# A change to a kernel

A Trainium2 kernel in Tile for eight cores. Each change is traced through the code before it is run; then its result is given, and at the end why.

## The reference

~~~python
import math
import jax, jax.numpy as jnp
from jax import lax
import numpy as np
D_MODEL = 1024
BATCH = 1
SEQ = 2048
DEPTH = 1
HEAD_DIM = 64
A_Q_HEADS = 8
A_KV_HEADS = 2
A_GROUP = A_Q_HEADS // A_KV_HEADS
B_HEADS = 4
B_V_DIM = 2 * HEAD_DIM
A_Q = A_Q_HEADS * HEAD_DIM
A_KV = A_KV_HEADS * HEAD_DIM
B_QK = B_HEADS * 2 * HEAD_DIM
B_V = B_HEADS * B_V_DIM
MIX_WIDTH = A_Q + B_V
IN_WIDTH = A_Q + 2 * A_KV + 2 * B_QK + B_V
D_FF = 4 * D_MODEL
GRID_W = 64
ROPE_THETA = 10000.0
REL_BUCKETS = 32
REL_MAX_DIST = 128
Q_BLOCK = 128
EPS = 1e-6
kernel_name = "hymba_style_gqa_diffattn_encoder_layer"
def rmsnorm(x, g):
    xf = x.astype(jnp.float32)
    y = xf * lax.rsqrt(jnp.mean(xf * xf, axis=-1, keepdims=True) + EPS)
    return (y * g.astype(jnp.float32)).astype(x.dtype)
def axial_rope_tables(seq_len, dtype):
    rows = seq_len // GRID_W
    row = jnp.broadcast_to(jnp.arange(rows)[:, None], (rows, GRID_W)).reshape(-1).astype(jnp.float32)
    col = jnp.broadcast_to(jnp.arange(GRID_W)[None, :], (rows, GRID_W)).reshape(-1).astype(jnp.float32)
    half = HEAD_DIM // 2
    inv_freq = 1.0 / (ROPE_THETA ** (jnp.arange(0, half, 2, dtype=jnp.float32) / half))
    ang_r = row[:, None] * inv_freq[None, :]
    ang_c = col[:, None] * inv_freq[None, :]
    return tuple(t.astype(dtype) for t in (jnp.cos(ang_r), jnp.sin(ang_r), jnp.cos(ang_c), jnp.sin(ang_c)))
def rope_rotate(x, cos, sin):
    x1, x2 = jnp.split(x, 2, axis=-1)
    c = cos[None, :, None, :]
    s = sin[None, :, None, :]
    return jnp.concatenate([x1 * c - x2 * s, x2 * c + x1 * s], axis=-1)
def apply_axial_rope(x, tables):
    cr, sr, cc, sc = tables
    xr, xc = jnp.split(x, 2, axis=-1)
    return jnp.concatenate([rope_rotate(xr, cr, sr), rope_rotate(xc, cc, sc)], axis=-1)
def t5_bucket(rel):
    nb = REL_BUCKETS // 2
    max_exact = nb // 2
    ret = (rel > 0).astype(jnp.int32) * nb
    n = jnp.abs(rel)
    nf = jnp.maximum(n, 1).astype(jnp.float32)
    large = max_exact + (jnp.log(nf / max_exact) / math.log(REL_MAX_DIST / max_exact) * (nb - max_exact)).astype(jnp.int32)
    large = jnp.minimum(large, nb - 1)
    return ret + jnp.where(n < max_exact, n, large)
def gqa_axial_attention(q, k, v):
    B, S = q.shape[0], q.shape[1]
    nblk = S // Q_BLOCK
    scale = HEAD_DIM ** -0.5
    qb = q.reshape(B, nblk, Q_BLOCK, A_KV_HEADS, A_GROUP, HEAD_DIM).transpose(1, 0, 3, 4, 2, 5)
    kt = k.transpose(0, 2, 1, 3)
    vt = v.transpose(0, 2, 1, 3)
    def block(qblk):
        s = jnp.einsum('bkgqd,bksd->bkgqs', qblk, kt).astype(jnp.float32) * scale
        p = jax.nn.softmax(s, axis=-1)
        return jnp.einsum('bkgqs,bksd->bkgqd', p.astype(vt.dtype), vt)
    o = lax.map(block, qb)
    return o.transpose(1, 0, 4, 2, 3, 5).reshape(B, S, A_Q)
def differential_attention(q, k, v, lam, rel_bias):
    B, S = q.shape[0], q.shape[1]
    nblk = S // Q_BLOCK
    scale = HEAD_DIM ** -0.5
    qb = q.reshape(B, nblk, Q_BLOCK, B_HEADS, 2, HEAD_DIM).transpose(1, 0, 3, 4, 2, 5)
    kt = k.transpose(0, 2, 3, 1, 4)
    vt = v.transpose(0, 2, 1, 3)
    starts = jnp.arange(nblk, dtype=jnp.int32) * Q_BLOCK
    k_pos = jnp.arange(S, dtype=jnp.int32)
    lam32 = lam.astype(jnp.float32)
    def block(args):
        qblk, start = args
        q_pos = start + jnp.arange(Q_BLOCK, dtype=jnp.int32)
        bucket = t5_bucket(k_pos[None, :] - q_pos[:, None])
        bias = rel_bias[bucket].astype(jnp.float32).transpose(2, 0, 1)
        s = jnp.einsum('bhcqd,bhcsd->bhcqs', qblk, kt).astype(jnp.float32) * scale + bias[None, :, None]
        p = jax.nn.softmax(s, axis=-1)
        attn = p[:, :, 0] - lam32 * p[:, :, 1]
        return jnp.einsum('bhqs,bhse->bhqe', attn.astype(vt.dtype), vt)
    o = lax.map(block, (qb, starts))
    return o.transpose(1, 0, 3, 2, 4).reshape(B, S, B_HEADS, B_V_DIM)
def setup_float32(seed: int = 0) -> dict:
    key = jax.random.key(0)
    ks = jax.random.split(key, 20)
    f32 = jnp.float32
    nrm = lambda k, shape, s: jax.random.normal(k, shape, f32) * s
    return {
        "x": nrm(ks[0], (BATCH, SEQ, D_MODEL), 1.0),
        "attn_norm_g": 1.0 + nrm(ks[1], (DEPTH, D_MODEL), 0.05),
        "w_in": nrm(ks[2], (DEPTH, D_MODEL, IN_WIDTH), D_MODEL ** -0.5),
        "a_q_norm_g": 1.0 + nrm(ks[3], (DEPTH, HEAD_DIM), 0.05),
        "a_k_norm_g": 1.0 + nrm(ks[4], (DEPTH, HEAD_DIM), 0.05),
        "b_q_norm_g": 1.0 + nrm(ks[5], (DEPTH, HEAD_DIM), 0.05),
        "b_k_norm_g": 1.0 + nrm(ks[6], (DEPTH, HEAD_DIM), 0.05),
        "lambda_q1": nrm(ks[7], (DEPTH, HEAD_DIM), 0.1),
        "lambda_k1": nrm(ks[8], (DEPTH, HEAD_DIM), 0.1),
        "lambda_q2": nrm(ks[9], (DEPTH, HEAD_DIM), 0.1),
        "lambda_k2": nrm(ks[10], (DEPTH, HEAD_DIM), 0.1),
        "b_subln_g": 1.0 + nrm(ks[11], (DEPTH, B_V_DIM), 0.05),
        "rel_bias": nrm(ks[12], (REL_BUCKETS, B_HEADS), 0.5),
        "w_out": nrm(ks[13], (DEPTH, MIX_WIDTH, D_MODEL), MIX_WIDTH ** -0.5),
        "mlp_norm_g": 1.0 + nrm(ks[14], (DEPTH, D_MODEL), 0.05),
        "w_up": nrm(ks[15], (DEPTH, D_MODEL, D_FF), D_MODEL ** -0.5),
        "w_down": nrm(ks[16], (DEPTH, D_FF, D_MODEL), D_FF ** -0.5),
    }
def reference_float32(x, attn_norm_g, w_in, a_q_norm_g, a_k_norm_g, b_q_norm_g, b_k_norm_g,
              lambda_q1, lambda_k1, lambda_q2, lambda_k2, b_subln_g, rel_bias,
              w_out, mlp_norm_g, w_up, w_down):
    B, S, _ = x.shape
    rope_tables = axial_rope_tables(S, x.dtype)
    split_pts = np.cumsum([A_Q, A_KV, A_KV, B_QK, B_QK])[:].tolist()
    for l in range(DEPTH):
        h = rmsnorm(x, attn_norm_g[l])
        proj = jnp.einsum('bsd,de->bse', h, w_in[l])
        qa, ka, va, qb, kb, vb = jnp.split(proj, split_pts, axis=-1)
        qa = rmsnorm(qa.reshape(B, S, A_Q_HEADS, HEAD_DIM), a_q_norm_g[l])
        ka = rmsnorm(ka.reshape(B, S, A_KV_HEADS, HEAD_DIM), a_k_norm_g[l])
        qa = apply_axial_rope(qa, rope_tables).reshape(B, S, A_KV_HEADS, A_GROUP, HEAD_DIM)
        ka = apply_axial_rope(ka, rope_tables)
        va = va.reshape(B, S, A_KV_HEADS, HEAD_DIM)
        out_a = gqa_axial_attention(qa, ka, va)
        lambda_init = 0.8 - 0.6 * math.exp(-0.3 * l)
        lam = (jnp.exp(jnp.sum(lambda_q1[l].astype(jnp.float32) * lambda_k1[l].astype(jnp.float32)))
               - jnp.exp(jnp.sum(lambda_q2[l].astype(jnp.float32) * lambda_k2[l].astype(jnp.float32)))
               + lambda_init)
        qb = rmsnorm(qb.reshape(B, S, B_HEADS, 2, HEAD_DIM), b_q_norm_g[l])
        kb = rmsnorm(kb.reshape(B, S, B_HEADS, 2, HEAD_DIM), b_k_norm_g[l])
        vb = vb.reshape(B, S, B_HEADS, B_V_DIM)
        ob = differential_attention(qb, kb, vb, lam, rel_bias)
        out_b = (rmsnorm(ob, b_subln_g[l]) * (1.0 - lambda_init)).reshape(B, S, B_V)
        mixed = jnp.concatenate([out_a, out_b], axis=-1)
        x = x + jnp.einsum('bse,ed->bsd', mixed, w_out[l])
        h = rmsnorm(x, mlp_norm_g[l])
        u = jnp.einsum('bsd,df->bsf', h, w_up[l])
        u = jnp.square(jax.nn.relu(u))
        x = x + jnp.einsum('bsf,fd->bsd', u, w_down[l])
    return x
_drawn_inputs = setup_float32
def setup_float32(seed=0):
    import zlib
    import numpy as np
    out = dict(_drawn_inputs(seed))
    spreads = {}
    factors = {'a_q_norm_g': 8.0,
     'a_k_norm_g': 8.0,
     'lambda_k1': 23.44,
     'lambda_q2': 31.866,
     'lambda_k2': 53.156,
     'lambda_q1': 8.0}
    for name, (base, spread) in spreads.items():
        noise = np.random.default_rng([zlib.crc32(name.encode()), seed]).standard_normal(out[name].shape)
        drawn = base * np.exp(spread * noise) if base else spread * noise
        out[name] = __import__('jax').numpy.asarray(drawn.astype(out[name].dtype))
    for name, factor in factors.items():
        out[name] = (out[name] * factor).astype(out[name].dtype)
    return out
def setup_inputs():
    return {k: jnp.asarray(v).astype(jnp.bfloat16) for k, v in setup_float32(0).items()}
def reference(**inputs):
    out = reference_float32(**{k: v.astype(jnp.float32) for k, v in inputs.items()})
    return jax.tree.map(lambda v: v.astype(jnp.bfloat16), out)
~~~

## The kernel

This version passes the check below. Parts that the changes do not touch are left out, as marked.

~~~python
import math
from contextlib import ExitStack
import numpy as np
import ml_dtypes
import concourse.bass as bass
from concourse import mybir
F32 = mybir.dt.float32
BF = mybir.dt.bfloat16
FH = mybir.dt.float16
ACT = mybir.ActivationFunctionType
ALU = mybir.AluOpType
AX = mybir.AxisListType
EPS = 1e-6
LAMBDA_INIT = 0.8 - 0.6 * math.exp(0.0)
GROUPS = [list(range(8))]
LAG = 5
FIRST = 1
def input_shard_spec():
    return {"x": (None, ("core_a", "core_b", "hbm"), None)}
def _rope_tables():
    half = 32
    inv = (1.0 / (np.float32(10000.0) ** (np.arange(0, half, 2, dtype=np.float32) / np.float32(half)))).astype(np.float32)
    pos = np.arange(2048)
    ar = (pos // 64).astype(np.float32)[:, None] * inv[None, :]
    ac = (pos % 64).astype(np.float32)[:, None] * inv[None, :]
    cr, sr, cc, sc = np.cos(ar), np.sin(ar), np.cos(ac), np.sin(ac)
    c = np.concatenate([cr, cr, cc, cc], axis=1)
    s = np.concatenate([-sr, sr, -sc, sc], axis=1)
    return np.concatenate([c, s], axis=1).astype(np.float32)
def _bucket(rel):
    n = np.abs(rel)
    edges = np.array([12, 16, 23, 32, 46, 64, 91])
    large = 8 + (n[..., None] >= edges).sum(-1)
    return (rel > 0) * 16 + np.where(n < 8, n, np.minimum(large, 15))
# ... lines 35 to 50 left out
def _far_tables():
    t = np.zeros((8, 32, 2304), np.float32)
    for r in range(8):
        t[r, _bucket(np.arange(2304) - 256 * r - 255), np.arange(2304)] = 1.0
    return t.reshape(256, 2304).astype(ml_dtypes.bfloat16)
def _consts():
    c = np.zeros((128, 256), np.float32)
    c[:, 0:128] = np.eye(128)
    c[:, 128:256] = np.eye(128)[::-1]
    return c.astype(ml_dtypes.bfloat16)
def kernel(tc, ins, outs):
    nc = tc.nc
    out = outs[0]
    E_ = mybir.EngineType
    PE = E_.PE
# ... lines 66 to 71 left out
    onef_d = nc.inline_tensor(_far_tables(), name="bias_onehot_all")
    wf_d = nc.dram_tensor("bias_line_all", [4, 2304], BF)
    krow = np.zeros((2, 2, 2048), np.float16)
    krow[0, 0], krow[1, 1] = 64.0, 64.0
    krow_d = nc.inline_tensor(krow.reshape(2, 4096), name="k_rows")
    w_d = nc.dram_tensor("bias_line", [4, 1024], BF)
    es = ExitStack()
    P0 = es.enter_context(tc.sbuf_pool(name="P0", bufs=1))
    Ws = ExitStack()
    W = Ws.enter_context(tc.sbuf_pool(name="W", bufs=1, side="right"))
    KVs = ExitStack()
    KV = KVs.enter_context(tc.sbuf_pool(name="KV", bufs=1))
    INs = ExitStack()
    TM = INs.enter_context(tc.sbuf_pool(name="TM", bufs=1, side="right"))
    IN = INs.enter_context(tc.sbuf_pool(name="IN", bufs=1, side="right"))
    PS = es.enter_context(tc.psum_pool(name="PS", bufs=3))
    def b2(name, dt=F32):
        return PS.tile([128, 2, 512] if dt == F32 else [128, 2, 1024], dt, name=name, tag="b2")
    def po(name, dt=F32):
        return PS.tile([128, 2, 512] if dt == F32 else [128, 2, 1024], dt, name=name, tag="o", bufs=1)
    warm = P0.tile([128, 1], F32, name="warm")
    nc.vector.memset(warm[:], 1.0)
    wz = P0.tile([128, 512], BF, name="wz")
    nc.vector.memset(wz[:], 0.0)
    wps = b2("ps_warm")
    def warm_pe(n):
        for _ in range(n):
            nc.tensor.matmul(wps[:, 0, 0:96], lhsT=wz[:, 0:128], rhs=wz[:, 0:96], start=True, stop=True)
    qaug = KV.tile([128, 8, 256], FH, name="qaug")
    kaug = KV.tile([128, 2, 8, 256], FH, name="kaug")
    nc.vector.memset(kaug[64:128], 0.0)
    nc.vector.memset(qaug[64:128], 0.0)
    x_sb = P0.tile([128, 2, 1024], BF, name="x_sb")
    xv = ins["x"][0].rearrange("(t p) d -> p t d", p=128)
    w_in = ins["w_in"][0].rearrange("(c p) n -> p c n", p=128)
    cons = P0.tile([128, 256], BF, name="cons")
    w_kb, w_vb, w_qb = {}, {}, {}
    w_qb[1] = IN.tile([128, 8, 256], BF, name="w_qb1")
    gT = IN.tile([16, 128], BF, name="gT")
    w_kva = IN.tile([128, 8, 256], BF, name="w_kva")
    w_qa = IN.tile([128, 8, 512], BF, name="w_qa")
    for w, k, i in ((w_kb, "kb", 0), (w_vb, "vb", 0), (w_qb, "qb", 0), (w_kb, "kb", 1), (w_vb, "vb", 1)):
        w[i] = IN.tile([128, 8, 256], BF, name="w_%s%d" % (k, i))
    def load_half(w, i, c0):
        nc.sync.dma_start(out=w[i][:], in_=w_in[:, :, c0 + i * 256:c0 + (i + 1) * 256])
    rope = IN.tile([128, 2, 128], F32, name="rope")
    oneh = IN.tile([32, 1032], BF, name="oneh")
    gb = KV.tile([128, 2, 64], BF, name="gb")
    g2 = KV.tile([128, 2], BF, name="g2")
    lamv = KV.tile([128, 4, 64], BF, name="lamv")
    subg = KV.tile([128, 128], BF, name="subg")
    rb = KV.tile([32, 4], BF, name="rb")
    rbs = KV.tile([32, 4], BF, name="rbs")
    pro = ExitStack()
    two = ExitStack()
    two.enter_context(tc.manual_schedule(engines={E_.Pool, E_.PE}))
    pro.enter_context(tc.manual_schedule(engines={E_.SP, E_.Activation, E_.DVE}))
    warm_pe(74)
    nc.sync.dma_start(out=x_sb[:, 0, :], in_=xv[:, 0, :])
    nc.scalar.dma_start(out=x_sb[:, 1, :], in_=xv[:, 1, :])
    nc.gpsimd.dma_start(out=cons[:], in_=cons_d[:, :])
    nc.scalar.preload_act_table_set("natural_log_exp_and_others")
    nc.sync.dma_start(out=gT[0:8, :], in_=ins["attn_norm_g"][0].rearrange("(c p) -> c p", p=128))
    nc.sync.dma_start(out=gT[8:16, :], in_=ins["mlp_norm_g"][0].rearrange("(c p) -> c p", p=128))
    nc.sync.dma_start(out=w_kva[:], in_=w_in[:, :, 512:768])
    nc.gpsimd.dma_start(out=gb[:, 1, :], in_=ins["a_k_norm_g"][0].partition_broadcast(128))
    nc.gpsimd.dma_start(out=gb[:, 0, :], in_=ins["a_q_norm_g"][0].partition_broadcast(128))
    nc.gpsimd.dma_start(out=rb[:], in_=ins["rel_bias"][:, :])
    frow = IN.tile([128, 256], BF, name="frow")
    nc.gpsimd.dma_start(out=frow[:, 0:64], in_=ins["b_q_norm_g"][0].partition_broadcast(128))
    nc.gpsimd.dma_start(out=frow[:, 64:128], in_=ins["b_k_norm_g"][0].partition_broadcast(128))
    nc.gpsimd.dma_start(out=frow[:, 128:256], in_=ins["rel_bias"].rearrange("b h -> (b h)").partition_broadcast(128))
    pid_s = nc.sync.partition_id()
    nc.sync.dma_start(
        out=rope[:], in_=rope_d[bass.ds(pid_s * 256, 256), :].rearrange("(t p) c -> p t c", p=128)
    )
    nc.sync.dma_start(out=w_qa[:], in_=w_in[:, :, 0:512])
    nc.sync.dma_start(out=oneh[:], in_=oneh_d[bass.ds(pid_s * 32, 32), :])
    load_half(w_kb, 0, 1280)
    load_half(w_vb, 0, 1792)
    load_half(w_qb, 0, 768)
    nc.sync.dma_start(out=kaug[64:66].rearrange("p k s t -> p (k s t)"), in_=krow_d[:, :])
    for i, k in enumerate(["b_q_norm_g", "b_k_norm_g"]):
        for c in range(2):
            nc.sync.dma_start(out=g2[c * 64:(c + 1) * 64, i:i + 1], in_=ins[k][0].rearrange("(p o) -> p o", o=1))
    ident, anti = cons[:, 0:128], cons[:, 128:256]
    identh = P0.tile([128, 128], FH, name="identh")
    nc.vector.tensor_copy(out=identh[:], in_=ident)
    onesc = P0.tile([128, 1], BF, name="onesc")
    nc.vector.memset(onesc[:], 1.0)
    recvA = KV.tile([128, 8, 516], FH, name="recvA")
    recvBt = KV.tile([128, 2, 8, 1028], BF, name="recvBt")
    recvB = [recvBt[:, i] for i in range(2)]
    sendA = IN.tile([128, 516], FH, name="sendA")
    sendB = [(IN, KV)[i].tile([128, 1028], BF, name="sendB%d" % i) for i in range(2)]
    vA_s = sendA[:, 256:516].bitcast(BF).rearrange("p (t k e) -> p t k e", t=2, k=2)
    vB_s = [t[:, 512:1028].rearrange("p (t h e) -> p t h e", t=2, h=2) for t in sendB]
    nc.vector.memset(vA_s[:, :, :, 64:65], 1.0)
    for t in vB_s:
        nc.vector.memset(t[:, :, :, 128:129], 1.0)
    qpair = KV.tile([128, 4, 256], FH, name="qpair")
    qbT = KV.tile([128, 4, 256], BF, name="qbT")
    mpad = KV.tile([128, 2, 66], BF, name="mpad")
    mhalf = KV.tile([128, 16], F32, name="mhalf")
    nc.gpsimd.memset(mhalf[:], -0.5)
    nc.gpsimd.memset(mpad[:], 0.0)
    epsc = P0.tile([128, 1], F32, name="epsc")
    nc.vector.memset(epsc[:], EPS)
    def rsqrt_act(ms, n, pool, tag):
        a = pool.tile([128, n], F32, name="rsa", tag=tag)
        nc.scalar.activation(out=a[:], in_=ms, func=ACT.Ln, bias=epsc[:])
        nc.scalar.activation(out=a[:], in_=a[:], func=ACT.Exp, scale=-0.5)
        return a
    gcol = P0.tile([128, 16], F32, name="gcol")
    xT = IN.tile([128, 8, 256], FH, name="xT")
    ssx = TM.tile([128, 2], F32, name="x_ss")
    rx = []
    for tb in range(2):
        junk = TM.tile([128, 1024], BF, name="x_sq%d" % tb, tag="x_sq")
        nc.scalar.activation(
            out=junk[:], in_=x_sb[:, tb, :], func=ACT.Square, scale=1.0 / 32, accum_out=ssx[:, tb:tb + 1]
        )
        rx.append(rsqrt_act(ssx[:, tb:tb + 1], 1, TM, "x%d" % tb))
    dgs = []
    for tb in range(2):
        dg = TM.tile([128, 128], FH, name="dg%d" % tb)
        nc.vector.tensor_scalar(out=dg[:], in0=ident, scalar1=rx[tb][:], scalar2=None, op0=ALU.mult)
        dgs.append(dg)
    for tb in range(2):
        ps = b2("ps_x%d" % tb)
        for c in range(8):
            nc.tensor.matmul(
                ps[:, c // 4, (c % 4) * 128:(c % 4 + 1) * 128], lhsT=x_sb[:, tb, c * 128:(c + 1) * 128], rhs=dgs[tb][:],
                start=True, stop=True,
            )
        if tb == 0:
            pg = po("pg", BF)
            nc.tensor.transpose(pg[:, 0, 0:16], gT[:], ident[0:16, 0:16])
            nc.vector.tensor_copy(out=gcol[:], in_=pg[:, 0, 0:16])
        warm_pe(8 + 12 * tb)
        nc.vector.tensor_tensor(
            out=xT[:, 0:4, tb * 128:(tb + 1) * 128],
            in0=ps[:, 0, :].rearrange("p (c t) -> p c t", c=4),
            in1=gcol[:, 0:4].unsqueeze(2).to_broadcast([128, 4, 128]),
            op=ALU.mult,
        )
        for c in range(4, 8):
            nc.scalar.activation(
                out=xT[:, c, tb * 128:(tb + 1) * 128], in_=ps[:, 1, (c - 4) * 128:(c - 3) * 128], func=ACT.Copy,
                scale=gcol[:, c:c + 1],
            )
    ropeq = IN.tile([128, 2, 2, 64], FH, name="ropeq")
    ropek = IN.tile([128, 2, 2, 64], FH, name="ropek")
    def fold_rope(tab, gi, scl):
        g = gb[:, gi, :]
        gs = IN.tile([128, 2, 64], F32, name="gs%d" % gi)
        nc.vector.tensor_scalar(out=gs[:, 0, :], in0=g, scalar1=scl, scalar2=None, op0=ALU.mult)
        gv = g.rearrange("p (a b c) -> p a b c", a=2, b=2)
        gw = gs[:, 1, :].rearrange("p (a b c) -> p a b c", a=2, b=2)
        nc.vector.tensor_scalar(out=gw[:, :, 0, :], in0=gv[:, :, 1, :], scalar1=scl, scalar2=None, op0=ALU.mult)
        nc.vector.tensor_scalar(out=gw[:, :, 1, :], in0=gv[:, :, 0, :], scalar1=scl, scalar2=None, op0=ALU.mult)
        nc.vector.tensor_tensor(
            out=tab[:], in0=rope[:].rearrange("p t (a d) -> p t a d", a=2),
            in1=gs[:].unsqueeze(1).to_broadcast([128, 2, 2, 64]), op=ALU.mult
        )
    fold_rope(ropek, 1, 1.0)
    fb = IN.tile([128, 192], F32, name="fb")
    nc.vector.scalar_tensor_tensor(
        out=fb[:, 0:64], in0=frow[:, 0:64], scalar=8.0, in1=frow[:, 64:128], op0=ALU.mult, op1=ALU.mult
    )
    nc.vector.tensor_scalar(out=fb[:, 64:192], in0=frow[:, 128:256], scalar1=2.0, scalar2=None, op0=ALU.mult)
    nc.vector.scalar_tensor_tensor(out=fb[:], in0=fb[:], scalar=-1.0, in1=fb[:], op0=ALU.mult, op1=ALU.max)
    fm = IN.tile([128, 2], F32, name="fm")
    nc.vector.tensor_reduce(out=fm[:, 0:1], in_=fb[:, 0:64], axis=AX.X, op=ALU.max)
    nc.vector.tensor_reduce(out=fm[:, 1:2], in_=fb[:, 64:192], axis=AX.X, op=ALU.max)
    fi = P0.tile([1, 2], I32, name="fi")
    ff = KV.tile([128, 1], F32, name="ff")
    nc.vector.tensor_scalar(
        out=ff[:], in0=fm[:, 0:1], scalar1=fm[:, 1:2], scalar2=60.0, op0=ALU.add, op1=ALU.is_lt
# ... lines 251 to 253 left out
    def proj(w, n, name, ps=None, part=range(16)):
        if ps is None:
            ps = b2(name)
        for tb in range(2):
            for c in range(8):
                if tb * 8 + c not in part:
                    continue
                nc.tensor.matmul(
                    ps[:, tb, 0:n], lhsT=xT[:, c, tb * 128:(tb + 1) * 128], rhs=w[:, c, 0:n], start=(c == 0), stop=(c == 7)
                )
        return ps
    def hn_sq(src, n, name):
        sq = TM.tile([128, 2, n, 64], F32, name=name + "_sq", tag="sq%d" % n)
        nc.scalar.activation(out=sq[:], in_=src, func=ACT.Square, scale=0.125)
        return sq
    def hn_r(sq, n, name, eng=nc.vector):
        ms = TM.tile([128, 2 * n], F32, name=name + "_ms", tag="ms%d" % n)
        eng.tensor_reduce(
            out=ms[:], in_=sq[:].rearrange("p t h d -> p (t h) d"), axis=AX.X, op=ALU.add
        )
        return rsqrt_act(ms[:], 2 * n, TM, "hn%d" % n)
    def hn_xn(src, r, n, name, dt):
        xn = TM.tile([128, 2, n, 64], dt, name=name + "_xn", tag="xn%d%s" % (n, dt))
        rv = r[:].rearrange("p (t h) -> p t h", t=2)
        nc.vector.tensor_tensor(
            out=xn[:], in0=src, in1=rv.unsqueeze(3).to_broadcast([128, 2, n, 64]), op=ALU.mult
        )
        return xn
    def do_rope(xn, tab, n, name):
        t1 = TM.tile([128, 2, n, 64], FH, name=name + "_t1", tag="t1%d" % n)
        t2 = TM.tile([128, 2, n, 64], FH, name=name + "_t2", tag="t2%d" % n)
        if n == 8:
            ob = TM.tile([128, 4, 2, 2, 64], FH, name=name + "_ro", tag="ro%d" % n)
        else:
            ob = TM.tile([128, 2, n, 64], FH, name=name + "_ro", tag="ro%d" % n)
        for tb in range(2):
            nc.vector.tensor_tensor(
                out=t1[:, tb], in0=xn[:, tb], in1=tab[:, tb, 0, :].unsqueeze(1).to_broadcast([128, n, 64]), op=ALU.mult
            )
            xw = xn[:, tb].rearrange("p n (a b c) -> p n a b c", a=2, b=2)
            tv = t2[:, tb].rearrange("p n (a b c) -> p n a b c", a=2, b=2)
            sv = tab[:, tb, 1, :].rearrange("p (a b c) -> p a b c", a=2, b=2)
            for b in range(2):
                nc.vector.tensor_tensor(
                    out=tv[:, :, :, b, :],
                    in0=xw[:, :, :, 1 - b, :],
                    in1=sv[:, :, b, :].unsqueeze(1).to_broadcast([128, n, 2, 16]),
                    op=ALU.mult,
                )
# ... lines 303 to 312 left out
    PA = KVs.enter_context(tc.sbuf_pool(name="PA", bufs=2))
    mps = {}
    def a_max(g):
        j, u = g // 8, g % 8
        tb, ch = u // 4, u % 4
        if ch == 0:
            mps[j, tb] = PA.tile([128, 2, 4], F32, name="mp", tag="mp")
        mp = mps[j, tb]
        ps = b2("ps_mx")
        for kk in range(2):
            nc.tensor.matmul(
                ps[:, kk, :],
                lhsT=qpair[kk * 64:(kk + 1) * 64, j, tb * 128:(tb + 1) * 128],
                rhs=recvA[kk * 64:(kk + 1) * 64, ch * 2:ch * 2 + 2, 0:256],
                start=True,
                stop=True,
            )
        nc.vector.tensor_reduce(out=mp[:, :, ch], in_=ps[:], axis=AX.X, op=ALU.max)
        if ch == 3:
            nc.vector.tensor_reduce(out=mpad[:, tb, 64:66], in_=mp[:], axis=AX.X, op=ALU.max)
    def a_aug(j, tb):
        ps = b2("ps_mt")
        nc.tensor.matmul(ps[0:66, 0, 0:128], lhsT=mpad[:, tb, :], rhs=ident, start=True, stop=True)
        nc.vector.tensor_scalar(
            out=qaug[64:66, :, tb * 128:(tb + 1) * 128].rearrange("p (k j) q -> p k j q", k=2)[:, :, j, :],
            in0=ps[64:66, 0, 0:128].unsqueeze(1).to_broadcast([2, 2, 128]),
            scalar1=-1.0 / 64, scalar2=None, op0=ALU.mult,
        )
    def hv(ps, n):
        return ps[:, :, 0:n * 64].rearrange("p t (h d) -> p t h d", h=n)
    def transpose8(tp, bank, src, idt):
        for tb in range(2):
            xf = src[:, tb].rearrange("p n d -> p (n d)")
            for h in range(4):
                nc.tensor.transpose(
                    tp[:, bank, h * 256 + tb * 128:h * 256 + (tb + 1) * 128], xf[:, h * 128:(h + 1) * 128], idt
                )
    def bias_lines():
        wl = IN.tile([4, 1024], BF, name="wl")
        ps = b2("p_w")
        for i in range(2):
            nc.tensor.matmul(ps[0:4, i, :], lhsT=rbs[:], rhs=oneh[:, i * 512:(i + 1) * 512], start=True, stop=True)
        nc.scalar.activation(out=wl[:], in_=ps[0:4].rearrange("p a b -> p (a b)"), func=ACT.Exp)
        nc.sync.dma_start(out=w_d[:, :], in_=wl[:])
        rbb = IN.tile([32, 4, 128], BF, name="rbb")
        nc.gpsimd.tensor_copy(out=rbb[:], in_=rbs[:].unsqueeze(2).to_broadcast([32, 4, 128]))
        return rbb
    cfar = KV.tile([128, 4, 8], F32, name="cfar")
    ebias = KV.tile([128, 4, 768], BF, name="ebias")
    def near_bias():
        w = w_d[:, :]
        for i, y in enumerate((129, 1, 257, 129, 513, 769)):
            nc.sync.dma_start(
                out=ebias[:, :, i * 128:(i + 1) * 128], in_=bass.AP(w.tensor, w.offset + y, [[1, 128], [1024, 4], [1, 128]])
            )
    def half_copy(ps, name, into=None):
        pc, sq = into or (
            TM.tile([128, 2, 4, 64], F32, name=name + "_pc", tag="hpc", bufs=3)[:],
            TM.tile([128, 2, 4, 64], F32, name=name + "_sq", tag="hsq", bufs=2)[:],
        )
        nc.scalar.copy(out=pc, in_=hv(ps, 4))
        nc.scalar.activation(out=sq, in_=pc, func=ACT.Square, scale=0.125)
        return pc, sq
    def half_ms_pool(sq):
        sq = sq.rearrange("p t h d -> p (t h) d")
        n = 32
        while n:
            nc.gpsimd.tensor_tensor(out=sq[:, :, 0:n], in0=sq[:, :, 0:n], in1=sq[:, :, n:2 * n], op=ALU.add)
            n //= 2
        return sq[:, :, 0]
    def half_ms(sq, name):
        ms = TM.tile([128, 8], F32, name=name + "_ms")
        nc.vector.tensor_reduce(out=ms[:], in_=sq.rearrange("p t h d -> p (t h) d"), axis=AX.X, op=ALU.add)
        return ms[:]
    def half_apply(pc, ms, name, pool=TM):
        r = rsqrt_act(ms, 8, pool, name)
        xn = pool.tile([128, 2, 4, 64], BF, name=name + "_xn")
        for tb in range(2):
            nc.gpsimd.tensor_tensor(
                out=xn[:, tb], in0=pc[:, tb], in1=r[:, tb * 4:tb * 4 + 4].unsqueeze(2).to_broadcast([128, 4, 64]), op=ALU.mult
            )
        return xn
    def kb_send(i, xk):
        tp = b2("tp_kb", BF) if i else po("tp_kb", BF)
        for tb in range(2):
            for h in range(2):
                nc.tensor.transpose(
                    tp[:, 0, h * 256 + tb * 128:h * 256 + (tb + 1) * 128],
                    xk[:, tb, h * 2:h * 2 + 2].rearrange("p n d -> p (n d)"), ident,
                )
        nc.scalar.copy(out=sendB[i][:, 0:512], in_=tp[:, 0, 0:512])
        cc.remote_dma_broadcast_einops(recvB[i], sendB[i][:], remote_sem=semB[i], repeat="R p f -> S p R f")
        cc.wait_inc(semB[i], 16, acquire=[recvB[i]])
    def vb_copy(i, ps):
        nc.scalar.copy(out=vB_s[i][:, :, :, 0:128], in_=ps[:, :, 0:256].rearrange("p t (h e) -> p t h e", h=2))
    def qb_transpose(i, xq):
        tp = b2("tp_qb")
        for tb in range(2):
            for h in range(2):
                nc.tensor.matmul(
                    tp[:, 0, h * 256 + tb * 128:h * 256 + (tb + 1) * 128],
                    lhsT=xq[:, tb, h * 2:h * 2 + 2].rearrange("p n d -> p (n d)"), rhs=anti, start=True, stop=True,
                )
        nc.scalar.activation(
            out=qbT[:, i * 2:i * 2 + 2, :].rearrange("p h t -> p (h t)"), in_=tp[:, 0, :], func=ACT.Copy, scale=gqz[:]
        )
    def far_bias():
        ps = po("p_cf")
        for h in range(4):
            nc.tensor.matmul(ps[:, 0, h * 8:h * 8 + 8], lhsT=rbb[:, h, :], rhs=oneh[:, 1024:1032], start=True, stop=True)
        nc.scalar.activation(out=cfar[:].rearrange("p h r -> p (h r)"), in_=ps[:, 0, 0:32], func=ACT.Exp)
    ccs = ExitStack()
    cc = ccs.enter_context(tc.collective(replica_groups=GROUPS, shared_outs=[recvA[:], recvBt[:]], sems=3))
# ... lines 426 to 430 left out
    fold_rope(ropeq, 0, 0.125)
    pqa = [b2("p_qa0"), po("p_qa1")]
    hq = [p[:, 0, :].rearrange("p (h d) -> p h d", h=8) for p in pqa]
    def proj_qa(tb, cs):
        for c in cs:
            nc.tensor.matmul(
                pqa[tb][:, 0, :], lhsT=xT[:, c, tb * 128:(tb + 1) * 128], rhs=w_qa[:, c, :], start=(c == 0), stop=(c == 7)
            )
    proj_qa(0, range(8))
    xn = hn_xn(hv(pka, 2), r, 2, "ka", FH)
    kr = do_rope(xn, ropek, 2, "ka")
    qsq = [TM.tile([128, 8, 64], F32, name="qa_sq%d" % tb, tag="qsq%d" % tb) for tb in range(2)]
    qms = [TM.tile([128, 8], F32, name="qa_ms%d" % tb) for tb in range(2)]
    qxn = [TM.tile([128, 8, 64], FH, name="qa_xn%d" % tb) for tb in range(2)]
    qro = [TM.tile([128, 4, 2, 64], FH, name="qa_ro%d" % tb) for tb in range(2)]
    def qa_sq(tb):
        nc.scalar.activation(out=qsq[tb][:], in_=hq[tb], func=ACT.Square, scale=0.125)
    def qa_ms(tb):
        nc.vector.tensor_reduce(out=qms[tb][:], in_=qsq[tb][:], axis=AX.X, op=ALU.add)
    def qa_xn(tb, r):
        nc.vector.tensor_tensor(out=qxn[tb][:], in0=hq[tb], in1=r[:].unsqueeze(2).to_broadcast([128, 8, 64]), op=ALU.mult)
    def qa_rope(tb):
        t1, t2 = qa_products(tb)
        qa_add(tb, t1, t2)
    def qa_products(tb):
        t1 = TM.tile([128, 8, 64], FH, name="qa_t1", tag="qa_t1")
        t2 = TM.tile([128, 8, 64], FH, name="qa_t2", tag="qa_t2")
        nc.vector.tensor_tensor(
            out=t1[:], in0=qxn[tb][:], in1=ropeq[:, tb, 0, :].unsqueeze(1).to_broadcast([128, 8, 64]), op=ALU.mult
        )
        xw = qxn[tb][:].rearrange("p n (a b c) -> p n a b c", a=2, b=2)
        tv = t2[:].rearrange("p n (a b c) -> p n a b c", a=2, b=2)
        sv = ropeq[:, tb, 1, :].rearrange("p (a b c) -> p a b c", a=2, b=2)
        for b in range(2):
            nc.vector.tensor_tensor(
                out=tv[:, :, :, b, :], in0=xw[:, :, :, 1 - b, :],
                in1=sv[:, :, b, :].unsqueeze(1).to_broadcast([128, 8, 2, 16]), op=ALU.mult,
            )
        return t1, t2
    def qa_add(tb, t1, t2):
        nc.vector.tensor_tensor(
            out=qro[tb][:].rearrange("p j k d -> p k j d"), in0=t1[:].rearrange("p (k j) d -> p k j d", k=2),
            in1=t2[:].rearrange("p (k j) d -> p k j d", k=2), op=ALU.add
        )
    def qa_transpose(tb):
        tp = po("tp_qp", FH)
        for j in range(4):
            nc.tensor.transpose(
                tp[:, 0, j * 128:(j + 1) * 128], qro[tb][:, j].rearrange("p k d -> p (k d)"), identh[:]
            )
        nc.scalar.copy(
            out=qpair[:, :, tb * 128:(tb + 1) * 128], in_=tp[:, 0, 0:512].rearrange("p (j q) -> p j q", j=4)
        )
    qa_sq(0)
    proj_qa(1, range(5))
    qa_ms(0)
    rq0 = rsqrt_act(qms[0][:], 8, TM, "qa0")
    tp = b2("tp_ka", FH)
    for tb in range(2):
        nc.tensor.transpose(tp[:, 0, tb * 128:(tb + 1) * 128], kr[:, tb].rearrange("p n d -> p (n d)"), identh[:])
    proj_qa(1, range(5, 8))
    nc.vector.tensor_copy(out=sendA[:, 0:256], in_=tp[:, 0, 0:256])
# ... lines 493 to 502 left out
    rbb = bias_lines()
    rq1 = rsqrt_act(qms[1][:], 8, TM, "qa1")
    nc.sync.dma_start(out=kaug[0:64, 0], in_=recvA[0:64, :, 0:256])
    nc.sync.dma_start(out=kaug[0:64, 1], in_=recvA[64:128, :, 0:256])
    pkb = proj(w_kb[0], 256, "p_kb")
    qa_xn(1, rq1)
# ... lines 509 to 516 left out
    qa_transpose(1)
    nc.sync.dma_start(out=qaug[0:64, 0:4, :], in_=qpair[0:64, :, :])
    nc.sync.dma_start(out=qaug[0:64, 4:8, :], in_=qpair[64:128, :, :])
    load_half(w_qb, 1, 768)
    a_max(0)
# ... lines 522 to 528 left out
    gqk = KV.tile([128, 1], F32, name="gqk")
    nc.gpsimd.tensor_tensor(out=gqk[:], in0=g2[:, 0:1], in1=g2[:, 1:2], op=ALU.mult)
    gqz = KV.tile([128, 1], F32, name="gqz")
    nc.gpsimd.tensor_scalar(out=gqk[:], in0=gqk[:], scalar1=0.125, scalar2=None, op0=ALU.mult)
    nc.gpsimd.tensor_scalar(out=gqz[:], in0=gqk[:], scalar1=-1.0 / 64, scalar2=None, op0=ALU.add)
    nc.gpsimd.tensor_tensor(out=gqz[:], in0=gqz[:], in1=ff[:], op=ALU.mult)
    nc.gpsimd.tensor_scalar(out=gqz[:], in0=gqz[:], scalar1=1.0 / 64, scalar2=None, op0=ALU.add)
    a_max(3)
    pcq, sqq = half_copy(pqb, "qb0")
# ... lines 538 to 542 left out
    for i, k in enumerate(["lambda_q1", "lambda_q2", "lambda_k1", "lambda_k2"]):
        nc.sync.dma_start(out=lamv[:, i, :], in_=ins[k][0].partition_broadcast(128))
    nc.sync.dma_start(out=subg[:], in_=ins["b_subln_g"][0].partition_broadcast(128))
    near_bias()
    pro.close()
    neglam = KV.tile([128, 1], F32, name="neglam")
    subz = KV.tile([128, 128], BF, name="subz")
    gate_t = P0.tile([1, 1], BF, name="gate")
    w_out_sb = W.tile([128, 8, 1024], BF, name="w_out_sb")
    def late_consts():
        lp = KV.tile([128, 2, 64], F32, name="lp")
        ls = KV.tile([128, 2], F32, name="ls")
        le = KV.tile([128, 2], F32, name="le")
        nc.vector.tensor_tensor(out=lp[:], in0=lamv[:, 0:2, :], in1=lamv[:, 2:4, :], op=ALU.mult)
        nc.vector.tensor_reduce(out=ls[:], in_=lp[:], axis=AX.X, op=ALU.add)
        nc.scalar.activation(out=le[:], in_=ls[:], func=ACT.Exp)
        nc.gpsimd.tensor_tensor(out=neglam[:], in0=le[:, 1:2], in1=le[:, 0:1], op=ALU.subtract)
        nc.gpsimd.tensor_scalar(out=neglam[:], in0=neglam[:], scalar1=-LAMBDA_INIT, scalar2=None, op0=ALU.add)
        nc.gpsimd.tensor_scalar(out=subz[:], in0=subg[:], scalar1=ff[:], scalar2=None, op0=ALU.mult)
    kept = {}
    def lead_work(v):
        if v == 0:
            kept["xq0"] = half_apply(pcq, msq, "qb0")
            kept["v"] = proj(w_vb[1], 256, "p_vb", po("p_vb"), range(0, 8))
        elif v == 1:
            proj(w_vb[1], 256, "p_vb", kept["v"], range(8, 16))
            vb_copy(1, kept["v"])
            kept["mk"] = half_ms_pool(ck[1])
        elif v == 2:
            qb_transpose(0, kept["xq0"])
            kept["q"] = proj(w_qb[1], 256, "p_qb", po("p_qb"), range(0, 4))
        elif v == 3:
            proj(w_qb[1], 256, "p_qb", kept["q"], range(4, 16))
# ... lines 576 to 595 left out
    def load_up(pool, i, gate=True):
        t = pool.tile([128, 8, 1024], BF, name="w_up_sb%d" % i)
        if gate:
            nc.gpsimd.tensor_copy(out=t[0:1, 0, 0:1], in_=gate_t[:])
        nc.sync.dma_start(out=t[:], in_=w_up[:, :, i * 1024:(i + 1) * 1024])
        w_up_sb[i] = t
    Us = ExitStack()
    ATs = ExitStack()
    pools = {}
    def open_pools():
        INs.close()
        U = Us.enter_context(tc.sbuf_pool(name="U", bufs=1, side="right", reuse_waits="tile"))
        pools["U"] = U
        pools["PB"] = ATs.enter_context(tc.sbuf_pool(name="PB", bufs=2, side="right", reuse_waits="tile"))
    def load_rest():
        nc.gpsimd.tensor_copy(out=gate_t[:], in_=sendB[1][0:1, 0:1])
        nc.gpsimd.tensor_copy(out=w_out_sb[0:1, 0, 0:1], in_=gate_t[:])
        nc.sync.dma_start(out=w_out_sb[:], in_=ins["w_out"][0].rearrange("(c p) n -> p c n", p=128))
        load_up(pools["U"], 0)
        load_up(pools["U"], 1)
    mixed = P0.tile([128, 2, 1024], BF, name="mixed")
    slow = P0.tile([128, 2, 512], BF, name="slow")
    nc.gpsimd.memset(slow[:], 0.0)
    mixA = mixed[:, :, 0:512].rearrange("p t (k j e) -> p t k j e", k=2, j=4)
    slots = {}
    for e in (nc.vector, nc.gpsimd):
        p_ = e.partition_id()
        slots[e] = (e, e.snap(p_), e.snap((p_ + 7) % 8), e.snap((p_ + 1) % 8))
    ptB = {}
    def b_scores(h, s):
        if s == 0:
            ptB[h] = pools["PB"].tile([128, 8, 2, 2, 256], BF, name="ptB", tag="ptB")
        pt = ptB[h]
        st = b2("stB")
        for kt in range(2):
            for c in range(2):
                nc.tensor.matmul(
                    st[:, c, kt * 256:(kt + 1) * 256],
                    lhsT=recvB[h // 2][c * 64:(c + 1) * 64, s, (h % 2) * 256 + kt * 128:(h % 2) * 256 + kt * 128 + 128],
                    rhs=qbT[c * 64:(c + 1) * 64, h, :],
                    start=True,
                    stop=True,
                )
        nc.scalar.activation(
            out=pt[:, s, :, :, :].rearrange("p c k q -> p (c k q)"),
            in_=st[:].rearrange("p c q -> p (c q)"),
            func=ACT.Exp,
        )
    def b_vscale(h):
        for t in range(2):
            vo = 512 + t * 258 + (h % 2) * 129
            v = recvB[h // 2][:, :, vo:vo + 129]
            nc.gpsimd.tensor_tensor(
                out=v, in0=v, in1=cfar[:, h, :].unsqueeze(2).to_broadcast([128, 8, 129]), op=ALU.mult
            )
    def b_fix(h):
        pt = ptB[h]
        def fix(eng, sl, kt0, kt1, q0, q1, e0, e1):
            a = pt[:, bass.ds(sl, 1), :, kt0:kt1, q0:q1].rearrange("p s c k q -> p (s c) (k q)")
            e = ebias[:, h, e0:e1].unsqueeze(1).to_broadcast([128, 2, e1 - e0])
            eng.tensor_tensor(out=a, in0=a, in1=e, op=ALU.mult)
        (dv, sm, _, _), (gp, _, sl_, sr) = slots[nc.vector], slots[nc.gpsimd]
        fix(dv, sm, 0, 2, 0, 256, 0, 512)
        fix(gp, sl_, 1, 2, 0, 128, 512, 640)
        fix(gp, sr, 0, 1, 128, 256, 640, 768)
    started = set()
    uid = [0]
    def acc(o, bank, ap, lhsT, rhs, last):
        key = (uid[0], bank)
        nc.tensor.matmul(
            ap, lhsT=lhsT, rhs=rhs, start=key not in started, stop=last, skip_group_check=True
        )
        started.add(key)
    def b_pv(h, s, o):
        pt = ptB[h]
        for kt in range(2):
            vofs = 512 + kt * 258 + (h % 2) * 129
            for i in range(4):
                bank, ofs = (0, i * 129) if i < 3 else (1, 0)
                acc(
                    o, bank, o[:, bank, ofs:ofs + 129], pt[:, s, i // 2, kt, (i % 2) * 128:(i % 2 + 1) * 128],
                    recvB[h // 2][:, s, vofs:vofs + 129], s == 7 and kt == 1,
                )
    osBs = {}
    def b_evac(h, o):
        os_ = PA.tile([128, 4, 129], F32, name="osB", tag="osB", bufs=2)
        nc.vector.tensor_copy(out=os_[:, 0:3, :], in_=o[:, 0, 0:387].rearrange("p (i e) -> p i e", i=3))
        nc.vector.tensor_copy(out=os_[:, 3, :], in_=o[:, 1, 0:129])
        osBs[h] = os_
    def b_post(h, dst=None, gain=None):
# ... lines 686 to 688 left out
        r = PA.tile([128, 4], F32, name="rB", tag="rB")
# ... lines 690 to 693 left out
        ob = PA.tile([128, 2, 128], F32, name="obB", tag="obB", bufs=1)
        for qb in range(2):
            t = PA.tile([128, 128], F32, name="tB", tag="tB")
# ... lines 697 to 702 left out
        yc = PA.tile([128, 2, 128], F32, name="ycB", tag="ycB", bufs=1)
        nc.vector.tensor_scalar(out=yc[:], in0=ob[:], scalar1=-(2.0 ** 72), scalar2=2.0 ** 72, op0=ALU.max, op1=ALU.min)
        yield
        sq = PA.tile([128, 2, 128], F32, name="sqB", tag="sqB", bufs=1)
        nc.vector.scalar_tensor_tensor(out=sq[:], in0=yc[:], scalar=2.0 ** -64, in1=yc[:], op0=ALU.mult, op1=ALU.mult)
        yield
        ss = PA.tile([128, 2], F32, name="ssB", tag="ssB")
        nc.vector.tensor_reduce(out=ss[:], in_=sq[:], axis=AX.X, op=ALU.add)
        yield
        fin = PA.tile([128, 2], F32, name="finB", tag="finB")
# ... lines 713 to 716 left out
        ms = PA.tile([128, 2], F32, name="msB", tag="msB")
# ... lines 718 to 721 left out
        rr = PA.tile([128, 2], F32, name="rrB", tag="rrB")
        nc.gpsimd.tensor_tensor(out=rr[:], in0=ms[:], in1=mhalf[:, 0:2], op=ALU.pow)
        yield
        nc.vector.tensor_tensor(out=rr[:], in0=rr[:], in1=fin[:], op=ALU.mult)
# ... lines 726 to 733 left out
    def a_scores(j, u):
        tb, kv, half = u // 4, (u // 2) % 2, u % 2
        h = kv * 4 + j
        st = b2("stA")
        for i in range(8):
            nc.tensor.matmul(
                st[:, i // 4, (i % 4) * 128:(i % 4 + 1) * 128],
                lhsT=kaug[:, kv, half * 4 + i // 2, (i % 2) * 128:(i % 2 + 1) * 128],
                rhs=qaug[:, h, tb * 128:(tb + 1) * 128],
                start=True,
                stop=True,
            )
        pt = PA.tile([128, 8, 128], BF, name="ptA", tag="ptA", bufs=LAG + 3)
        nc.scalar.activation(
            out=pt[:].rearrange("p k q -> p (k q)"), in_=st[:].rearrange("p k q -> p (k q)"), func=ACT.Exp
        )
        ptA[j, u] = pt
    def a_pv(j, u, o):
        tb, kv, half = u // 4, (u // 2) % 2, u % 2
        pt = ptA[j, u]
        ofs = 129 + (kv * 2 + tb) * 65
        for i in range(8):
            vofs = 256 + (i % 2) * 130 + kv * 65
            acc(
                o, 1, o[:, 1, ofs:ofs + 65], pt[:, i, :],
                recvA[:, half * 4 + i // 2, vofs:vofs + 65].bitcast(BF), half == 1 and i == 7,
            )
    def a_evac(j, o):
        ov = o[:, 1, 129:389].rearrange("p (k t e) -> p t k e", k=2, t=2)
        r = PA.tile([128, 2, 2], F32, name="rA", tag="rA")
        nc.vector.reciprocal(out=r[:], in_=ov[:, :, :, 64])
        nc.vector.tensor_tensor(
            out=mixA[:, :, :, j, :], in0=ov[:, :, :, 0:64], in1=r[:].unsqueeze(3).to_broadcast([128, 2, 2, 64]), op=ALU.mult
        )
    mixT = P0.tile([128, 8, 256], BF, name="mixT")
    xps = {}
    def xacc(d, cs):
        if d // 4 not in xps:
            xps[d // 4] = b2("x1T%d" % (d // 4))
        t = xps[d // 4]
        uid[0] = 100 + d // 4
        ap = t[:, (d % 4) // 2, (d % 2) * 256:(d % 2 + 1) * 256]
        for c in cs:
            if c < 0:
                for tb in range(2):
                    acc(t, (d % 4) // 2, ap[:, tb * 128:(tb + 1) * 128], x_sb[:, tb, d * 128:(d + 1) * 128], ident, False)
            else:
                acc(t, (d % 4) // 2, ap, w_out_sb[:, c, d * 128:(d + 1) * 128], mixT[:, c, :], c == 7)
    def mix_t(c0, n):
        tp = b2("tp_mix")
        flat = tp[:].rearrange("p a b -> p (a b)")
        for c in range(c0, c0 + n):
            for tb in range(2):
                nc.tensor.matmul(
                    flat[:, (c - c0) * 256 + tb * 128:(c - c0) * 256 + (tb + 1) * 128],
                    lhsT=mixed[:, tb, c * 128:(c + 1) * 128], rhs=ident if c < 4 else anti, start=True, stop=True,
                )
        nc.scalar.copy(out=mixT[:, c0:c0 + n, :].rearrange("p c t -> p (c t)"), in_=flat[:, 0:n * 256])
# ... lines 792 to 840 left out
    with tc.If(safe == 0, preferred_fallthrough_block=False), tc.sbuf_pool(name="SL", bufs=1, side="right") as SL:
        s1 = pools["PB"].tile([128, 8192], BF, name="s1", tag="ptB")
        onef, wlf = s1[0:32, 0:2304], s1[0:4, 2304:4608]
        nc.sync.dma_start(out=onef, in_=onef_d[bass.ds(pid_s * 32, 32), :])
        ps = b2("ps_sl")
# ... lines 846 to 851 left out
        cm = SL.tile([128, 2], F32, name="cm")
# ... lines 853 to 858 left out
        hf4 = SL.tile([128, 4, 2176], BF, name="hf4")
# ... lines 860 to 868 left out
        yf = SL.tile([128, 2, 128], BF, name="yf")
        qz = SL.tile([128, 128], BF, name="qz")
        mx = SL.tile([128, 3], F32, name="mx")
# ... lines 872 to 939 left out
    ML = es.enter_context(tc.sbuf_pool(name="ML", bufs=1, reuse_waits="tile"))
    MT = es.enter_context(tc.sbuf_pool(name="MT", bufs=2, reuse_waits="tile"))
    hT = ML.tile([128, 8, 256], BF, name="hT")
    sqT = ML.tile([128, 8, 256], BF, name="sqT")
    x1b = ML.tile([128, 8, 256], BF, name="x1b")
    x1 = ML.tile([128, 2, 1024], F32, name="x1")
# ... lines 946 to 960 left out
    for i in range(4):
        t = ML.tile([128, 8, 1024], BF, name="w_dn%d" % i)
# ... lines 963 to 966 left out
    uT = ML.tile([128, 32, 256], BF, name="uT")
    def up(f4):
        ps = b2("ps_u")
# ... lines 970 to 982 left out
        ur = MT.tile([128, 1024], BF, name="ur", tag="ur")
# ... lines 984 to 987 left out
    r2 = P0.tile([128, 2], F32, name="r2")
# ... lines 989 to 991 left out
        ps = po("ps_ss")
        for tb in range(2):
# ... lines 994 to 1000 left out
        for tb in range(2):
# ... lines 1002 to 1008 left out
    ysb = ML.tile([128, 2, 1024], BF, name="ysb")
    Us.close()
    YP = es.enter_context(tc.sbuf_pool(name="YP", bufs=1, side="right", reuse_waits="tile"))
    pieces = [(0, 0, 512), (0, 512, 512), (1, 0, 256), (1, 256, 256), (1, 512, 256), (1, 768, 128), (1, 896, 128)]
    yall = [YP.tile([128, 8, n], BF, name="yall%d" % i) for i, (_, _, n) in enumerate(pieces)]
    with tc.collective(replica_groups=GROUPS, shared_outs=[y[:] for y in yall], sems=len(pieces)) as cc:
        for i, (tb, d0, n) in enumerate(pieces):
# ... lines 1016 to 1035 left out
~~~

## The check

Each version is built for the chip and then run in the instruction-level simulator with its race detector on. The run must end, and the outputs must be finite and agree with the reference within bounds. A version can fail by a data race, a semaphore race, a deadlock, NaN or inf, wrong values, a read of memory that it has not written, or a refusal by the build. The simulator fills memory that was never written with NaN and refuses most reads of bytes that still belong to an earlier tile. Tile gives a tile its slot at its first write; tiles of one tag take their slots in the order in which the code first writes them, while other ready work may be reordered; a deadlock over slots is found when the kernel is built.

## Change 1, to the kernel above

~~~diff
--- before.py
+++ after.py
@@ -99,7 +99,6 @@
             nc.tensor.matmul(wps[:, 0, 0:96], lhsT=wz[:, 0:128], rhs=wz[:, 0:96], start=True, stop=True)
     qaug = KV.tile([128, 8, 256], FH, name="qaug")
     kaug = KV.tile([128, 2, 8, 256], FH, name="kaug")
-    nc.vector.memset(kaug[64:128], 0.0)
     nc.vector.memset(qaug[64:128], 0.0)
     x_sb = P0.tile([128, 2, 1024], BF, name="x_sb")
     xv = ins["x"][0].rearrange("(t p) d -> p t d", p=128)
@@ -126,7 +125,7 @@
     two = ExitStack()
     two.enter_context(tc.manual_schedule(engines={E_.Pool, E_.PE}))
     pro.enter_context(tc.manual_schedule(engines={E_.SP, E_.Activation, E_.DVE}))
-    warm_pe(74)
+    warm_pe(60)
     nc.sync.dma_start(out=x_sb[:, 0, :], in_=xv[:, 0, :])
     nc.scalar.dma_start(out=x_sb[:, 1, :], in_=xv[:, 1, :])
     nc.gpsimd.dma_start(out=cons[:], in_=cons_d[:, :])
@@ -150,7 +149,6 @@
     load_half(w_kb, 0, 1280)
     load_half(w_vb, 0, 1792)
     load_half(w_qb, 0, 768)
-    nc.sync.dma_start(out=kaug[64:66].rearrange("p k s t -> p (k s t)"), in_=krow_d[:, :])
     for i, k in enumerate(["b_q_norm_g", "b_k_norm_g"]):
         for c in range(2):
             nc.sync.dma_start(out=g2[c * 64:(c + 1) * 64, i:i + 1], in_=ins[k][0].rearrange("(p o) -> p o", o=1))
@@ -175,6 +173,8 @@
     mhalf = KV.tile([128, 16], F32, name="mhalf")
     nc.gpsimd.memset(mhalf[:], -0.5)
     nc.gpsimd.memset(mpad[:], 0.0)
+    nc.gpsimd.memset(kaug[64:128], 0.0)
+    nc.sync.dma_start(out=kaug[64:66].rearrange("p k s t -> p (k s t)"), in_=krow_d[:, :])
     epsc = P0.tile([128, 1], F32, name="epsc")
     nc.vector.memset(epsc[:], EPS)
     def rsqrt_act(ms, n, pool, tag):
@@ -185,39 +185,36 @@
     gcol = P0.tile([128, 16], F32, name="gcol")
     xT = IN.tile([128, 8, 256], FH, name="xT")
     ssx = TM.tile([128, 2], F32, name="x_ss")
-    rx = []
-    for tb in range(2):
-        junk = TM.tile([128, 1024], BF, name="x_sq%d" % tb, tag="x_sq")
-        nc.scalar.activation(
-            out=junk[:], in_=x_sb[:, tb, :], func=ACT.Square, scale=1.0 / 32, accum_out=ssx[:, tb:tb + 1]
-        )
-        rx.append(rsqrt_act(ssx[:, tb:tb + 1], 1, TM, "x%d" % tb))
-    dgs = []
-    for tb in range(2):
-        dg = TM.tile([128, 128], FH, name="dg%d" % tb)
-        nc.vector.tensor_scalar(out=dg[:], in0=ident, scalar1=rx[tb][:], scalar2=None, op0=ALU.mult)
-        dgs.append(dg)
+    dgs = [TM.tile([128, 128], FH, name="dg%d" % tb) for tb in range(2)]
+    junk = [TM.tile([128, 1024], BF, name="x_sq%d" % tb) for tb in range(2)]
+    nc.scalar.activation(out=junk[0][:], in_=x_sb[:, 0, :], func=ACT.Square, scale=1.0 / 32, accum_out=ssx[:, 0:1])
+    nc.vector.scalar_tensor_tensor(
+        out=junk[1][:], in0=x_sb[:, 1, :], scalar=1.0 / 1024, in1=x_sb[:, 1, :], op0=ALU.mult, op1=ALU.mult,
+        accum_out=ssx[:, 1:2],
+    )
+    rx = [rsqrt_act(ssx[:, tb:tb + 1], 1, TM, "x%d" % tb) for tb in range(2)]
+    pg = po("pg", BF)
+    nc.tensor.transpose(pg[:, 0, 0:16], gT[:], ident[0:16, 0:16])
+    nc.vector.tensor_scalar(out=dgs[0][:], in0=ident, scalar1=rx[0][:], scalar2=None, op0=ALU.mult)
+    nc.vector.tensor_copy(out=gcol[:], in_=pg[:, 0, 0:16])
+    nc.vector.tensor_scalar(out=dgs[1][:], in0=ident, scalar1=rx[1][:], scalar2=None, op0=ALU.mult)
     for tb in range(2):
         ps = b2("ps_x%d" % tb)
+        flat = ps[:].rearrange("p a b -> p (a b)")
         for c in range(8):
             nc.tensor.matmul(
-                ps[:, c // 4, (c % 4) * 128:(c % 4 + 1) * 128], lhsT=x_sb[:, tb, c * 128:(c + 1) * 128], rhs=dgs[tb][:],
-                start=True, stop=True,
-            )
-        if tb == 0:
-            pg = po("pg", BF)
-            nc.tensor.transpose(pg[:, 0, 0:16], gT[:], ident[0:16, 0:16])
-            nc.vector.tensor_copy(out=gcol[:], in_=pg[:, 0, 0:16])
-        warm_pe(8 + 12 * tb)
+                flat[:, c * 128:(c + 1) * 128], lhsT=x_sb[:, tb, c * 128:(c + 1) * 128], rhs=dgs[tb][:], start=True, stop=True
+            )
+        warm_pe((2, 10)[tb])
         nc.vector.tensor_tensor(
-            out=xT[:, 0:4, tb * 128:(tb + 1) * 128],
-            in0=ps[:, 0, :].rearrange("p (c t) -> p c t", c=4),
-            in1=gcol[:, 0:4].unsqueeze(2).to_broadcast([128, 4, 128]),
+            out=xT[:, 0:5, tb * 128:(tb + 1) * 128],
+            in0=flat[:, 0:640].rearrange("p (c t) -> p c t", c=5),
+            in1=gcol[:, 0:5].unsqueeze(2).to_broadcast([128, 5, 128]),
             op=ALU.mult,
         )
-        for c in range(4, 8):
+        for c in range(5, 8):
             nc.scalar.activation(
-                out=xT[:, c, tb * 128:(tb + 1) * 128], in_=ps[:, 1, (c - 4) * 128:(c - 3) * 128], func=ACT.Copy,
+                out=xT[:, c, tb * 128:(tb + 1) * 128], in_=flat[:, c * 128:(c + 1) * 128], func=ACT.Copy,
                 scale=gcol[:, c:c + 1],
             )
     ropeq = IN.tile([128, 2, 2, 64], FH, name="ropeq")
~~~

### Trace

1. The diff, in order.
- `nc.vector.memset(kaug[64:128], 0.0)` leaves the DVE; `warm_pe(74)` becomes `warm_pe(60)` on `wps`.
- The `krow_d` DMA into `kaug[64:66]` moves behind the `g2` DMAs; a Pool memset of `kaug[64:128]` stands just before it.
- `junk` becomes two tiles, `x_sq0` and `x_sq1`. The second square runs on the DVE with `accum_out=ssx[:, 1:2]`.
- The `pg` transpose (tag "o") moves ahead of `ps_x0`; the `gcol` copy sits between the two `dg` products.
- The DVE drain takes c=0..4 (`flat[:, 0:640]`), ACT takes c=5..7. Warm counts become 2 and 10.

2. Who writes `kaug[64:128]` before its first read? Pool zeroes 64 partitions, 2*8*256 = 4096 fp16 values each. Then SP writes rows 64 and 65, 4096 values each. These overlap on two rows from two engines, so order matters: zeros landing last would erase the 64.0 entries. The memset precedes the DMA in the code, both name the same tile, and Tile tracks WAW and emits the wait. Rows 0..63 come from the later `recvA` DMAs, which are disjoint. `a_scores` reads all 128 partitions much later, and every row has a writer.

3. Can SP now wait for ever? The `krow_d` DMA waits on Pool. Printed Pool work before it is DMA issues of `cons`, `gb`, `rb`, `frow`, then the `mhalf` and `mpad` memsets, none needing SP data. SP has already issued x half 0, `gT`, the weights and `g2` by then. No printed cycle exists. An fp16 SBUF memset is legal on Pool; no PSUM is involved.

4. Warm-up counts. `wps` is written with start and stop set in each matmul, and no printed line reads it. `wz` is still zeroed by the DVE before its first use. Removing 14 matmuls drops no wait, because correctness comes from tile dependencies.

5. The new square on the DVE. `junk[1]` is bf16 [128,1024]; both inputs are the same `x_sb[:, 1, :]`, so both start in quadrant 0 and the two-quadrant hazard of the Trainium skill's VectorE page does not arise. `accum_out` is fp32, so the sum is not kept in low precision. The scale is 1/1024 on x*x; the ACT version squares x/32, giving the same 1/1024. Sum over 1024 elements gives the mean square in both.
Does the accumulator add, or fold with `op1` (mult)? A product would collapse to zero and `Ln(0 + EPS)` would give rx near 1000, a wrong value. The printed lines do not define this builder argument. The Trainium skill describes accumulator outputs on the DVE without a rule for this instruction. An unknown, not a finding.

6. Order around `ssx` and `rx`. Column 0 is written by ACT, column 1 by the DVE. ACT order: Square, Ln and Exp on column 0, Ln and Exp on column 1. The DVE STT needs only `x_sb[:, 1]`, whose DMA ACT issues ahead of its Square, so ACT's second Ln waits on something that does not wait on ACT's Square, Ln or Exp. `rsqrt_act` uses tags `x0` and `x1`, so the two results hold separate slots. The accumulator's read by another engine is covered by Tile's RAW wait.

7. The `pg` move. PE order: 60 warm matmuls, transpose of `gT`, eight matmuls with `dgs[0]`, two warm, eight with `dgs[1]`, ten warm. DVE order: STT, `dgs[0]`, `gcol` from `pg`, `dgs[1]`, drain 0, drain 1.
The transpose needs `gT` (two SP DMAs) and `cons` (Pool DMA). `dgs[0]` needs rx[0]. `gcol` needs the transpose, which precedes the matmuls in the PE queue and needs no `dg`. `dgs[1]` follows `gcol`. PE tile 1 needs `dgs[1]`, which does not wait on tile 0's drain. No cycle closes. The whole of `gT` is written: rows 0..7 and 8..15.

8. PSUM slots. Tag "b2" has three: `wps`, `ps_x0`, `ps_x1`; these fit at once. Tag "o" has one: `pg`, released after `gcol`, before later `po` tiles. Three b2 tiles of two banks plus one "o" of two make eight banks, unchanged.

9. Addresses. `flat` is 2*512 = 1024 fp32 columns. c=0 is 0:128, c=3 is 384:512, c=4 is 512:640, c=7 is 896:1024. Each matmul output lies inside one bank. All have start set and none accumulates, so clearing the bank's bits harms nothing. The drain writes xT c=0..4 by DVE and c=5..7 by ACT: eight chunks, each once, with matching gains `gcol[:, 0:5]` and `gcol[:, c:c + 1]`.

10. Does the new split make a bank collision? The DVE now reads 512:640 in bank 1, while ACT reads 640:1024 of the same bank. Before, the DVE had bank 0 and ACT bank 1. The Trainium skill's PSUM page says that two readers on one bank and quadrant collide even at disjoint columns. So an order is required, and address disjointness does not supply one. Tile tracks by bank and serializes any same-bank pair of two engines within a tensor. Both accesses are to the one tile `ps`, `flat` being a view of it; the DVE read comes first in code and ACT waits for it. Manual scheduling fixes instruction order; these instructions stand outside any critical section, so the tracked waits apply. The DVE reading across two banks has a printed match: `a_max` reduces `ps[:]` over both. This closes, at a cost in time only.

11. Space. `x_sq` was one 2048-byte slot shared by tag; the two separate names now need 4096, a growth of 2048 bytes in TM. Other shapes are unchanged. TM, PA and the users of `half_apply` lie partly in left-out lines, so a total cannot be formed. The printed tiles of P0, W, KV, IN, TM and PA do fill most of the roughly 208 KiB usable, so a refusal for space remains possible but is not shown.

12. Remaining new operands. `dgs` are fp16 from a bf16 identity with an fp32 [128,1] scalar, as before. The matmul pairs bf16 `x_sb` with fp16 `dgs`, unchanged. `gcol[:, 0:5].unsqueeze(2)` broadcast to [128,5,128] matches `flat[:, 0:640]` viewed as (5,128) and the xT slice. The DVE takes only one PSUM input there, so the one-PSUM-input rule holds.

13. Weighing. No certain fault was found. The riskiest new access is the shared bank 1 read by DVE and ACT, closed by both reads being of the one tile `ps`, which Tile's bank tracking serializes. Left open are the fold of the STT accumulator (wrong values if not a sum) and 2 KiB more of SBUF (a refusal if the left-out tiles leave less). The forecast is that the version passes.

Verdict before the run: it passes the check (chance of passing: 75 in 100).

### Result

The version passed the check.

## Why change 1 passed

A near version produced NaN or inf:

~~~text
concourse.bass_interp.WorkerFailure: Worker process crashed during simulation: 1 (exit code 1), 2 (exit code 1), 3 (exit code 1), 4 (exit code 1), 5 (exit code 1), 6 (exit code 1), 7 (exit code 1), 8 (exit code 1)
Worker 1 raised bass_rust.NonfiniteError: dt.float32@stA_621_set:[[1024, 128], [1, 1024]]_acted has 10904 nonfinite elements, 8.319091796875%
(The other workers' errors are in this exception's `raised`, and on stderr.)
~~~

From that version to this one:

~~~diff
--- before.py
+++ after.py
@@ -150,5 +150,4 @@
     load_half(w_vb, 0, 1792)
     load_half(w_qb, 0, 768)
-    nc.sync.dma_start(out=kaug[64:66].rearrange("p k s t -> p (k s t)"), in_=krow_d[:, :])
     for i, k in enumerate(["b_q_norm_g", "b_k_norm_g"]):
         for c in range(2):
@@ -176,4 +175,5 @@
     nc.gpsimd.memset(mpad[:], 0.0)
     nc.gpsimd.memset(kaug[64:128], 0.0)
+    nc.sync.dma_start(out=kaug[64:66].rearrange("p k s t -> p (k s t)"), in_=krow_d[:, :])
     epsc = P0.tile([128, 1], F32, name="epsc")
     nc.vector.memset(epsc[:], EPS)
~~~

The fragile place is the overlap on `kaug` rows 64 and 65. `nc.gpsimd.memset(kaug[64:128], 0.0)` zeroes both, and the `krow_d` DMA into `kaug[64:66]` then puts 64.0 in row 64 for the first kv head and in row 65 for the second. The rule comes from how Tile works: it orders overlapping writes to one tile in code order, across engines. Here the memset comes first, so the wait holds the DMA behind it and the constants survive.

Those constants carry the softmax shift. `a_aug` writes the row maximum times `-1.0 / 64` into `qaug[64:66]`, and the product with 64.0 subtracts the maximum inside the `a_scores` matmul.

The near version had the DMA before the Pool memset, so the memset, ordered last, wiped the 64.0 entries. Scores reached `func=ACT.Exp` unshifted and some overflowed: the message names `stA` acted on, 10904 of 128 × 1024 = 131072 elements, or 8.319%. That the values are inf rather than NaN is likely, not printed. No race was reported, since the wrong order was itself enforced. In the earlier kernel the DVE memset stood well before the DMA.

The trace in hindsight. Step 2 decided the case: it asked whether "zeros landing last would erase the 64.0 entries" and closed it by "The memset precedes the DMA in the code", which is exactly what the near version reversed. Step 13 nevertheless ranked the shared bank 1 as the riskiest access and left this overlap out.

The pass settles, for the simulator, step 5's doubt over the `accum_out` fold and step 11's over 2048 more bytes: the values agreed and the build fitted. The fold had rested on unprinted builder behaviour, and the space total on left-out lines. The pass does not settle step 10: nothing printed says that the simulator reports two engines reading one bank, so the wait between the DVE and ACT reads of bank 1 still rests on Tile's bank tracking, and no chip run is shown.

To carry over. When a fill of a whole range moves to another engine or later in the code, check that every narrower write into that range still follows it in code order, because Tile enforces whichever order is written.
